# A change to a kernel

A Trainium2 kernel in Tile. Each change is traced through the code before it is run; then its result is given, and at the end why.

## The inputs

From the reference program:

~~~python
D_MODEL = 1024
BATCH = 1
SEQ = 512
DEPTH = 1
DEC_BATCH = 8
DEC_SEQ = 4
PAST_LEN = 4096
PAGE_SIZE = 128
D_RNN = D_MODEL
N_LRU_BLOCKS = 8
LRU_BLOCK = D_RNN // N_LRU_BLOCKS
CONV_LRU = 4
LRU_C = 8.0
N_HEADS = 8
N_KV = 2
HEAD_DIM = D_MODEL // N_HEADS
WINDOW = 128
N_BUCKETS = 32
MAX_EXACT = N_BUCKETS // 2
MAX_DISTANCE = 128
D_FF = 4 * D_MODEL
CONV_FF = 3
EPS = 1e-6
Q_COLS = N_HEADS * HEAD_DIM
KV_COLS = N_KV * HEAD_DIM
IN_COLS = D_RNN + Q_COLS + 2 * KV_COLS + 2 * D_MODEL
kernel_name = "hawk_swa_sink_convffn_step"
_drawn_inputs = setup_inputs
def setup_inputs(seed: int = 0) -> dict:
    key = jax.random.key(seed)
    ks = jax.random.split(key, 32)
    nrm = lambda k, shape, s: s * jax.random.normal(k, shape, jnp.float32)
    u = jax.random.uniform(ks[20], (DEPTH, D_RNN), jnp.float32, 0.9, 0.999)
    sa = u ** (1.0 / LRU_C)
    return {
        "x_prompt": nrm(ks[0], (BATCH, SEQ, D_MODEL), 1.0),
        "x_sample": nrm(ks[1], (DEC_BATCH, DEC_SEQ, D_MODEL), 1.0),
        "state_lru_h": nrm(ks[2], (DEPTH, DEC_BATCH, D_RNN), 0.5),
        "state_lru_conv": nrm(ks[3], (DEPTH, DEC_BATCH, CONV_LRU - 1, D_RNN), 1.0),
        "cache_win_k": nrm(ks[4], (DEPTH, DEC_BATCH, WINDOW, N_KV, HEAD_DIM), 1.0),
        "cache_win_v": nrm(ks[5], (DEPTH, DEC_BATCH, WINDOW, N_KV, HEAD_DIM), 1.0),
        "state_ffn_conv": nrm(ks[6], (DEPTH, DEC_BATCH, CONV_FF - 1, 2 * D_FF), 1.0),
        "norm_mix_pre": 1.0 + nrm(ks[7], (DEPTH, D_MODEL), 0.05),
        "norm_mix_post": 1.0 + nrm(ks[8], (DEPTH, D_MODEL), 0.05),
        "norm_ffn_pre": 1.0 + nrm(ks[9], (DEPTH, D_MODEL), 0.05),
        "norm_ffn_post": 1.0 + nrm(ks[10], (DEPTH, D_MODEL), 0.05),
        "w_in": nrm(ks[11], (DEPTH, D_MODEL, IN_COLS), D_MODEL ** -0.5),
        "conv_lru_w": nrm(ks[12], (DEPTH, CONV_LRU, D_RNN), CONV_LRU ** -0.5),
        "conv_lru_b": nrm(ks[13], (DEPTH, D_RNN), 0.01),
        "lru_wr": nrm(ks[14], (DEPTH, N_LRU_BLOCKS, LRU_BLOCK, LRU_BLOCK), LRU_BLOCK ** -0.5),
        "lru_br": nrm(ks[15], (DEPTH, D_RNN), 0.1),
        "lru_wi": nrm(ks[16], (DEPTH, N_LRU_BLOCKS, LRU_BLOCK, LRU_BLOCK), LRU_BLOCK ** -0.5),
        "lru_bi": nrm(ks[17], (DEPTH, D_RNN), 0.1),
        "lru_lambda": jnp.log(sa) - jnp.log1p(-sa),
        "w_lru_o": nrm(ks[18], (DEPTH, D_RNN, D_MODEL), D_RNN ** -0.5),
        "w_attn_o": nrm(ks[19], (DEPTH, Q_COLS, D_MODEL), Q_COLS ** -0.5),
        "w_out": nrm(ks[21], (DEPTH, D_MODEL, D_MODEL), D_MODEL ** -0.5),
        "attn_sink": nrm(ks[22], (DEPTH, N_HEADS), 1.0),
        "rel_bias": nrm(ks[23], (N_BUCKETS, N_HEADS), 0.5),
        "w_up": nrm(ks[24], (DEPTH, D_MODEL, 2 * D_FF), D_MODEL ** -0.5),
        "ffn_conv_w": nrm(ks[25], (DEPTH, CONV_FF, 2 * D_FF), CONV_FF ** -0.5),
        "ffn_conv_b": nrm(ks[26], (DEPTH, 2 * D_FF), 0.01),
        "w_down": nrm(ks[27], (DEPTH, D_FF, D_MODEL), D_FF ** -0.5),
    }
def setup_inputs(seed=0):
    import zlib
    import numpy as np
    out = dict(_drawn_inputs(seed))
    spreads = {}
    factors = {'ffn_conv_b': 6.958}
    for name, (base, spread) in spreads.items():
        noise = np.random.default_rng([zlib.crc32(name.encode()), seed]).standard_normal(out[name].shape)
        drawn = base * np.exp(spread * noise) if base else spread * noise
        out[name] = __import__('jax').numpy.asarray(drawn.astype(out[name].dtype))
    for name, factor in factors.items():
        out[name] = (out[name] * factor).astype(out[name].dtype)
    return out
~~~

## The kernel

This version passes the check below. Parts that the changes do not touch are left out, as marked.

~~~python
import math
from contextlib import ExitStack
import numpy as np
import concourse.bass as bass
import concourse.tile as tile
from concourse import mybir
from concourse.masks import make_identity
from concourse._compat import with_exitstack
F32 = mybir.dt.float32
F32R = mybir.dt.float32r
AF = mybir.ActivationFunctionType
ALU = mybir.AluOpType
AX = mybir.AxisListType
P = 128
D = 1024
KD = D // P
# ... lines 17 to 112 left out
def hawk_step(ctx, tc, I, O):
# ... lines 114 to 132 left out
    def RAW(name):
        return rp.tile([P, D], F32, tag="raw", name=name)
# ... lines 135 to 150 left out
    def stt(out, a, s_, b, op0, op1):
        dve.scalar_tensor_tensor(out=out, in0=a, scalar=s_, in1=b, op0=op0, op1=op1)
    side, now, serial, late, last, mids, after, taps = [], [0], [0], [], [], [], [], []
    def start_at(t, gen):
        serial[0] += 1
        side.append([t, serial[0], gen])
    def sides():
        for e in sorted((e for e in side if e[0] <= now[0]), key=lambda e: e[:2]):
            try:
                e[0] = now[0] + (next(e[2]) or 1)
            except StopIteration:
                side.remove(e)
    def tick(target=0, dt=1):
        now[0] += dt
# ... lines 165 to 170 left out
        for f in parts_ if now[0] < TURNED else parts_[::-1]:
# ... lines 172 to 285 left out
    def step(key, X, a, done, target=None, look=2, quick=False):
# ... lines 287 to 290 left out
        elif quick:
            mmhalf(ps, key, X, a, range(4))
            now[0] += 0.5
# ... lines 294 to 314 left out
        t0, n, src = TOK[i]
# ... lines 316 to 350 left out
    def newton_rstd(r, v, s_, sq):
        act.activation(r, sq, AF.Abs_reciprocal_sqrt, scale=1.0 / D, bias=epst)
        dve.tensor_scalar(v, sq, 1.0 / D, EPS, ALU.mult, ALU.add)
        mul(s_, r, r)
        stt(s_, s_, -0.5, v, ALU.mult, ALU.mult)
        stt(r, s_, 1.5, r, ALU.add, ALU.mult)
# ... lines 357 to 378 left out
    def hsplit(k, a, ps):
        g = pv[:, G_PRE + k:G_PRE + k + 1]
        act.activation(h.get(k, a, 0), ps, AF.Copy, scale=g)
        stt(h.get(k, a, 1), ps, g, f32(h.get(k, a, 0)), ALU.mult, ALU.subtract)
# ... lines 383 to 497 left out
    strow = drp.tile([32, D], F32, name="strow")
# ... lines 499 to 503 left out
        src = strow.rearrange("r (k a c) -> a r k c", a=4, c=32)
# ... lines 505 to 584 left out
        src = rrep[hp][:, :]
# ... lines 586 to 588 left out
    def cache_shift():
        for src, dst in (("cache_win_k", "s_win_k"), ("cache_win_v", "s_win_v")):
            act.dma_start(out=O[dst][0, :, 0:WIN - DT, :, :].rearrange("b j k d -> b (j k d)"),
# ... lines 592 to 597 left out
    def split_ps(X, k, a, ps, extra=()):
        n = HALF[a][1] - HALF[a][0]
        act.activation(X.get(k, a, 0), ps[:, :n], AF.Copy)
        for dst, src in extra:
            act.copy(dst, src)
        sub(X.get(k, a, 1), ps[:, :n], f32(X.get(k, a, 0)))
    def scaled(dst, ps, a):
        lo, hi = HALF[a]
        mul(dst, ps[:, :hi - lo], rep[:, lo:hi])
# ... lines 607 to 620 left out
    def k_done(kv, a, ps):
# ... lines 622 to 626 left out
        else:
            kt = SM(f"klast{kv}", [P, P])
            last.append(lambda: split_ps(K, kv, a, t, [(kn[:, kv, :], t[:, 256:288]), (kt, t[:, 128:256])]))
            start_at(now[0] + 2, k_out(kv, kt))
# ... lines 631 to 643 left out
    def v_done(kv, a, ps):
# ... lines 645 to 649 left out
        if a == 1:
            act.copy(vn[:, kv, :], v[:, SEQ:NT])
            start_at(now[0] + 1, v_tok(kv, v))
# ... lines 653 to 675 left out
    def attn_unit(hp, n):
# ... lines 677 to 691 left out
        stt(s3, ps[:, 0:2 * w].rearrange("p (h j) -> p h j", h=2), rq[:, n:n + 1], btab[hp][:, :, 2 * WIN - w:2 * WIN],
# ... lines 693 to 695 left out
        softmax_b(s3, 2, *se)
        yield
        blocks = tq.tile([P, 512], F32, tag="q", name=f"pb{hp}_{n}")[:, 0:2 * w]
        dve.transpose(blocks.rearrange("p (b x q) -> p b x q", b=4, q=32),
                      s[:, 0:2 * w].rearrange("p (x b k) -> p b x k", b=4, k=32))
        rows = drp.tile([P, 2 * w], F32, name=f"pd{hp}_{n}")
        nc.sync.dma_start(out=rows, in_=blocks)
        yield
        pt = tq.tile([P, 512], F32, tag="q", name=f"pt{hp}_{n}")[:, 0:2 * w]
        src = rows.rearrange("(a k) (b x) -> b k a x", a=4, b=4)
        for b in range(4):
            nc.sync.dma_start(out=pt[32 * b:32 * b + 32].rearrange("p (a x) -> p a x", a=4), in_=src[b])
        yield 3
        tH, tL = T(f"tH{hp}_{n}", F32R), T(f"tL{hp}_{n}", F32R)
        act.activation(tH[:, 0:2 * w], pt, AF.Copy)
        sub(tL[:, 0:2 * w], pt, f32(tH[:, 0:2 * w]))
        yield
        if n % 2 == 0:
            pvps[hp] = PX(f"pvp{hp}_{np_}")
        pvp = pvps[hp]
        o = pvp[:, (n % 2) * 256:(n % 2 + 1) * 256]
        for ch in range(nk):
            vh, vl = (V.t[kv][z][:, k0 + ch * P:k0 + (ch + 1) * P] for z in range(2))
            th, tl = (x[:, 0:2 * w].rearrange("p (y c q) -> p c y q", c=nk, q=32)[:, ch] for x in (tH, tL))
            mm(o, vh, th, ch == 0, False)
            mm(o, vl, th, False, False)
            mm(o, vh, tl, False, ch == nk - 1)
        if n % 2 == 1:
            yield
            parts_ = []
            for j in range(2):
                hd = 2 * hp + j
                if np_ == 0:
                    A.alloc(hd)
                src = pvp.rearrange("p (y h q) -> p y h q", h=2, q=32)[:, :, j, :]
                oh, ol = (A.get(hd, 0, z) if np_ == 0 else A.t[hd][z][:, 256:512] for z in range(2))
                oh, ol = (x.rearrange("p (y q) -> p y q", q=32) for x in (oh, ol))
                act.activation(oh, src, AF.Copy)
                parts_.append((ol, src, oh))
            for ol, src, oh in parts_:
                sub(ol, src, f32(oh))
    vnt = cp.tile([NKV * NS, HD], F32, name="vnt")
    pso = [None]
    def sample_rows():
        px = PX("pkn")
        pe.transpose(px[:64, 0:P], kn.rearrange("p k n -> p (k n)"), ident)
        pe.transpose(px[:64, P:2 * P], vn.rearrange("p k n -> p (k n)"), ident)
        yield
        knt = SM("knt", [NKV * NS, HD])
        dve.tensor_copy(knt, px[:64, 0:P])
        dve.tensor_copy(vnt, px[:64, P:2 * P])
        for t_, dst in ((knt, "s_win_k"), (vnt, "s_win_v")):
            for kv in range(NKV):
                pool.dma_start(out=O[dst][0, :, WIN - DT:WIN, kv, :], in_=t_[kv * NS:(kv + 1) * NS, :])
        yield
    def sample_attn(g):
        kcT = []
        kb = RAW(f"cache_win_k{g}")
        src = I["cache_win_k"][0, 4 * g:4 * g + 4].rearrange("b (e j) k (a d) -> a k j (b e) d", e=4, a=4)
        for kv in range(NKV):
            for a in range(4):
                nc.sync.dma_start(out=kb[32 * a:32 * a + 32, 512 * kv:512 * kv + 512].rearrange("p (x d) -> p x d", d=32),
                                  in_=src[a, kv])
        vraw = RAW(f"cache_win_v{g}").rearrange("p (b x) -> p b x", b=4)
        nc.sync.dma_start(out=vraw, in_=I["cache_win_v"][0, 4 * g:4 * g + 4].rearrange("b j k d -> j b (k d)"))
        yield 2
        kb4 = kb.rearrange("p (k b x) -> p k b x", k=NKV, b=4)
        for half in range(2):
            kt = S(f"kcT{g}{half}")
            dve.transpose(kt[:, 0:512].rearrange("p (b k x) -> p k b x", b=2, k=NKV), kb4[:, :, 2 * half:2 * half + 2, :])
            kcT.append(kt)
        yield
        ps = PX(f"pss{g}")
        qg = qs[:, 4 * g:4 * g + 4, :, :].rearrange("p b h t -> p (b h t)")
        mm(ps[:, 2 * WIN:SKEY], qg, kn.rearrange("p k n -> p (k n)"), True, True)
        for b in range(4):
            mm(ps[32 * b:32 * b + 32, 0:2 * WIN], qs[:, 4 * g + b, :, :].rearrange("p h t -> p (h t)"),
               kcT[b // 2][:, (b % 2) * 256:(b % 2) * 256 + 256], True, True)
        yield
        s = T(f"ss{g}")
# ... lines 776 to 782 stand in the diff
        pe.transpose(px[:, 0:P], s[:, 0:P], ident)
        pe.transpose(px[:, P:2 * P], s[:, P:2 * P], ident)
        pe.transpose(px[:64, 2 * P:3 * P], s[:, 2 * P:SKEY], ident)
        yield
        pt = T(f"spt{g}")
        dve.tensor_copy(pt[:, 0:2 * P], px[:, 0:2 * P])
        dve.tensor_copy(pt[:64, 2 * P:3 * P], px[:64, 2 * P:3 * P])
        yield
        po = PX(f"pso{g}")
        mm(po[:, 0:HD], pt[:64, 2 * P:3 * P], vnt, True, False)
        for kv in range(NKV):
            for b in range(4):
                mm(po[32 * b:32 * b + 32, 0:HD], pt[:, kv * P + 32 * b:kv * P + 32 * b + 32],
                   vraw[:, b, kv * HD:(kv + 1) * HD], False, kv == NKV - 1)
        yield
        so = T(f"so{g}")[:, 0:HD]
        dve.tensor_copy(so, po[:, 0:HD])
        yield
        px = PX(f"psot{g}")
        pe.transpose(px[:, 0:P], so, ident)
        yield
        ov = px[:, 0:P].rearrange("p (b h t) -> p b h t", b=4, h=NH)
        parts_ = [[A.t[hd][z][:, SEQ + 16 * g:SEQ + 16 * g + 16].rearrange("p (b t) -> p b t", b=4) for z in range(2)]
                  for hd in range(NH)]
        for hd, (oh, ol) in enumerate(parts_):
            act.activation(oh, ov[:, :, hd, :], AF.Copy)
        yield
        for hd, (oh, ol) in enumerate(parts_):
            sub(ol, ov[:, :, hd, :], f32(oh))
    stage = cp.tile([P, KD, 64], F32, name="stage")
    pool.memset(stage, 0.0)
    L = Full("l", HALF2)
    xrt, xc, rg, lt_t = {}, {}, {}, {}
    def xr_done(c, a, ps):
        if a == 0:
            xr = xrt[c] = T(f"xr{c}")
            pool.memset(xr[:, 0:3], 0.0)
            pool.tensor_copy(xr[:, SEQ + 3:SEQ + 3 + 7 * DB].rearrange("p (b i) -> p b i", b=DB)[:, :, 0:3],
                             stT[:, c, 0:24].rearrange("p (b i) -> p b i", b=DB))
            scaled(xr[:, 3:259], ps, 0)
            return
        xr = xrt[c]
        smpv = xr[:, SEQ + 3:SEQ + 3 + 7 * DB].rearrange("p (b i) -> p b i", b=DB)
        mul(xr[:, 259:515], ps[:, 0:256], rep[:, 256:512])
        mul(smpv[:, :, 3:7], ps[:, 256:288].rearrange("p (b t) -> p b t", b=DB),
            rep[:, SEQ:NT].rearrange("p (b t) -> p b t", b=DB))
        xc[c] = S(f"xc{c}")
        act.activation(xc[c][:, 0:FLAT], xr[:, 0:FLAT], AF.Identity, bias=pv[:, C_B + c:C_B + c + 1],
                       scale=pv[:, C_W + c:C_W + c + 1])
        taps.extend(lambda t=t: xr_tap(c, t) for t in range(1, 4))
    def xr_tap(c, t):
        xr = xrt[c]
        wv = pv[:, C_W + 8 * t + c:C_W + 8 * t + c + 1]
        stt(xc[c][:, 0:FLAT], xr[:, t:t + FLAT], wv, xc[c][:, 0:FLAT], ALU.mult, ALU.add)
        if t < 3:
            return
        smpv = xr[:, SEQ + 3:SEQ + 3 + 7 * DB].rearrange("p (b i) -> p b i", b=DB)
        pool.tensor_copy(stage[:, c, 0:3], xr[:, SEQ:SEQ + 3])
        pool.tensor_copy(stage[:, c, 3:27].rearrange("p (b i) -> p b i", b=DB), smpv[:, :, 4:7])
    def gates(c):
        xH, xL = T(f"xcH{c}", F32R), T(f"xcL{c}", F32R)
        act.activation(xH[:, 0:FLAT], xc[c][:, 0:FLAT], AF.Copy)
        sub(xL[:, 0:FLAT], xc[c][:, 0:FLAT], f32(xH[:, 0:FLAT]))
        rg[c] = cp.tile([P, SLOT], F32, name=f"rg{c}") if c < RG_APART else S(f"rg{c}")
        yield
        pss = []
        for z in range(2):
            wh, wl = (wunits[2 * wpos["wg", c // 4] + z][j][:, c % 4, :] for j in range(2))
            for a in range(2):
                f0 = slice(a * (FLAT // 2), (a + 1) * (FLAT // 2))
                ps = PX(f"pg{z}{a}_{c}")
                o = ps[:, :FLAT // 2]
                mm(o, wh, xH[:, f0], True, False)
                mm(o, wh, xL[:, f0], False, False)
                mm(o, wl, xH[:, f0], False, True)
                pss.append(ps)
        yield
        ig = T(f"ig{c}")
        for z, bcol, dst in ((0, C_BR, rg[c]), (1, C_BI, ig)):
            for a in range(2):
                f0 = slice(a * (FLAT // 2), (a + 1) * (FLAT // 2))
                act.activation(dst[:, f0], pss[2 * z + a][:, :FLAT // 2], AF.Sigmoid, bias=pv[:, bcol + c:bcol + c + 1])
        yield
        mul(xc[c][:, 0:FLAT], ig[:, 0:FLAT], xc[c][:, 0:FLAT])
    def lru_exp(c):
# ... lines 868 to 874 left out
        stt(t1, a2, 1.0, r_t, ALU.add, ALU.mult)
# ... lines 876 to 897 left out
    def lru_states():
# ... lines 899 to 903 left out
        for dst, r0, g, n in (("p_lru_conv", 0, 0, 3), ("s_lru_conv", 3, 0, 24), ("p_lru_h", 27, 0, 1), ("s_lru_h", 0, 1, 8)):
            d_ = O[dst][0] if dst.endswith("h") else O[dst][0].rearrange("b i d -> (b i) d")
# ... lines 906 to 946 left out
    def gate_done(dst, c, name, raw):
        def f(a, ps):
            lo, hi = HALF[a]
            if a == 0:
                dst[c] = S(f"{name}{c}")
            scaled(dst[c][:, lo:hi], ps, a)
            if a == 1 and not raw:
                start_at(now[0] + 1, once(gate_later, dst, c))
        return f
    def gate_later(dst, c):
        act.activation(dst[c][:, 0:NT], dst[c][:, 0:NT], AF.Sigmoid)
    for c in range(8):
        for a in range(2):
            step(("in", 28 + c), h, a, gate_done(sg, c, "ga", True), look=1 if now[0] + 1 >= GATES[0] else 2)
        start_at(GATES[0] + c + 1, once(gate_later, sg, c))
        for a in range(2):
            step(("in", c), h, a, lambda a, ps, c=c: xr_done(c, a, ps), look=1 if now[0] + 1 >= GATES[0] else 2)
# ... lines 964 to 968 left out
    for c in range(8):
        for a in range(2):
            step(("ao", c), A, a, ao_done(c), look=1 if now[0] + 1 <= GATES[3] + 2 else 2)
    for c in range(8):
        raw = 75 + 2 * c > GATES[7] + 1 and c < 7
        for a in range(2):
            step(("in", 20 + c), h, a, gate_done(gl, c, "gl", raw), look=1 if now[0] + 1 <= GATES[7] + 2 else 2)
        if raw:
            start_at(SCANS[7] + c - 1, once(gate_later, gl, c))
    start_at(now[0] + 8, lru_states())
# ... lines 979 to 983 left out
    start_at(now[0] + 3, x_again())
# ... lines 985 to 1000 left out
    def total(accs, n, nm):
        ps = PX("pst_" + nm)
        for z, acc in enumerate(accs):
            mm(ps[:, :n], ones, acc[:, :n], z == 0, z == len(accs) - 1)
        return ps
    def root_table(ps, n, nm):
        y, w = (T(f"{x}_{nm}")[:, :n] for x in ("ry", "rw"))
        act.activation(y, ps[:, :n], AF.Abs_reciprocal_sqrt, scale=1.0 / D, bias=epst)
        act.activation(w, y, AF.Square, scale=1.0 / 32.0)
        return y, w
    def root_newton(ps, n, y, w):
        stt(w, ps[:, :n], D * EPS, w, ALU.add, ALU.mult)
        stt(ps[:, :n], w, -3.0, y, ALU.add, ALU.mult)
        return ps
    def sq_sum(acc, src, n, first, nm):
        if first:
            act.activation(acc[:, :n], src, AF.Square)
        else:
            sq = T("sq_" + nm)
            act.activation(sq[:, :n], src, AF.Square)
            add(acc[:, :n], acc[:, :n], sq[:, :n])
# ... lines 1022 to 1048 left out
    def norm_chain(a, acc):
        lo, hi = HALF2[a]
        n = hi - lo
        with tc.high_priority(offset=HP):
            ps = total([acc], n, f"m{a}")
        yield YS[a]
        with tc.high_priority(offset=HP):
# ... lines 1056 to 1063 left out
            for c in range(0 if a else 8):
                m_ = mt[c][:, lo:hi]
                stt(m_, m_, pvn[:, G_POST + c:G_POST + c + 1], rep[:, :n], ALU.mult, ALU.mult)
                pool.tensor_tensor(out=x1_(c), in0=x1_(c), in1=m_, op=ALU.add)
                sq_sum(acc2, x1_(c), n, c == 0, f"x{a}_{c}")
            for g in range(6 if a else 0):
                for c in range(2 * g, 2 * g + 2) if g < 4 else ():
                    m_ = mt[c][:, lo:hi]
                    stt(m_, m_, pvn[:, G_POST + c:G_POST + c + 1], rep[:, :n], ALU.mult, ALU.mult)
# ... lines 1073 to 1084 left out
        with tc.high_priority(offset=HP):
# ... lines 1086 to 1089 left out
            def normed(c, dst):
                stt(dst, x1[c][:, lo:hi], pvn[:, G_FPRE + c:G_FPRE + c + 1], rep[:, :n], ALU.mult, ALU.mult)
# ... lines 1092 to 1126 left out
            for k in range(2):
                sub(first(k), first(k), second(k))
                stt(t2[k], first(k), -1.0, second(2 + k), ALU.mult, ALU.subtract)
# ... lines 1130 to 1146 left out
    def out_done(c, acc):
        def f(a, ps):
# ... lines 1149 to 1151 left out
            sq_sum(acc, mt[c][:, lo:hi], n, c == 0, f"wo{a}_{c}")
# ... lines 1153 to 1157 left out
    def ffn_prev():
        src = I["state_ffn_conv"].rearrange("o b i (m n) -> (o b i m) n", n=D)
        src = src.rearrange("(r g) (c a d) -> a r (g c) d", g=4, a=4, d=32)
        rows = [S(f"sf_rows{kk}")[:, 0:512] for kk in range(2)]
        for kk in range(2):
            for a in range(4):
                nc.sync.dma_start(out=rows[kk][32 * a:32 * a + 32].rearrange("p (x d) -> p x d", d=32),
                                  in_=src[a][:, 16 * kk:16 * kk + 16])
        yield 3
        for kk in range(2):
            dve.transpose(sf_groups(2 * kk, 2 * kk + 2), rows[kk])
# ... lines 1169 to 1196 left out
    units += [x[:3] for x in plan if x[0] == "s" or x[3] == 0 or x[:3] + (0,) in held] + [("dl", k, kk) for kk in range(2) for k in range(CH)]
# ... lines 1198 to 1258 left out
        src, hl = source(key), []
# ... lines 1260 to 1269 left out
        hl, src = usplit[key]
# ... lines 1271 to 1291 left out
    start_at(now[0] + 1, ffn_prev())
    for a in range(2):
        acc = T(f"acc{a}")
        for c in range(8):
            step(("out", c), M, a, out_done(c, acc), target=upto(("out", c), 1, 3), quick=True)
            if a == 1 and c >= 3:
                ahead(c - 2, 0)
        start_at(now[0] + NSTART[a], norm_chain(a, acc))
# ... lines 1300 to 1325 left out
    def tap(j, t):
# ... lines 1327 to 1330 left out
        else:
            y = yt[j][:, 0:FLATU]
            stt(y, u[:, t:t + FLATU], fv[:, 64 * t + j:64 * t + j + 1], y, ALU.mult, ALU.add)
    yt, zt = {}, {}
    F = Full("f")
    def glu(p_, stage_):
# ... lines 1337 to 1339 left out
        elif stage_ == 1:
            bv = fv[:, 192 + p_:193 + p_]
            z = zt[p_] = T(f"z{p_}")
            stt(z[:, 0:SEQ], yv[:, 0:SEQ], bv, yg[:, 0:SEQ], ALU.add, ALU.mult)
            vv = [samples(y_)[:, :, 0:4] for y_ in (yv, yg)]
            stt(z[:, SEQ:NT].rearrange("p (b t) -> p b t", b=DB), vv[0], bv, vv[1], ALU.add, ALU.mult)
# ... lines 1346 to 1468 left out
    xrows = drp.tile([2 * P, D], F32, name="xrows")
    def x1_turn(c):
# ... lines 1471 to 1475 left out
        dst = xrows.rearrange("(y q) (k a d) -> k a q y d", q=32, a=4, d=32)
        src = t_[:, 256:512].rearrange("p (y d) -> p y d", d=32)
        for a in range(4):
            nc.sync.dma_start(out=dst[c, a], in_=src[32 * a:32 * a + 32])
# ... lines 1480 to 1483 left out
    def rows2(buf, rows, nm):
        dr = drp.tile([P, D], F32, name=f"{nm}_blocks")
        nc.sync.dma_start(out=dr, in_=buf)
        src = dr.rearrange("(a q) (b x) -> b q a x", a=4, b=4)
        for b in range(4):
            nc.sync.dma_start(out=rows[32 * b:32 * b + 32].rearrange("q (a x) -> q a x", a=4), in_=src[b])
        r = rows.rearrange("p (a i c d) -> p i c a d", a=4, i=2, c=4)
        return [r[:, i] for i in range(2)]
    def by_block(ap):
        return ap.rearrange("p (c a d) -> p c a d", a=4, d=32)
    def ffn_states(g0, g1):
        os_ = O["s_ffn_conv"].rearrange("o b i (m n) -> (o b i m) n", n=D)
        os_ = os_.rearrange("(r g) (c a d) -> a r (g c) d", g=4, a=4, d=32)
        n = 256 * (g1 - g0)
        o1 = S(f"ffn_rows_s{g0}")
        dve.transpose(o1[:, 0:n], sf_groups(g0, g1))
        yield 0.5
        for a in range(4):
            pool.dma_start(out=os_[a][:, 8 * g0:8 * g1], in_=o1[32 * a:32 * a + 32, 0:n].rearrange("p (x d) -> p x d", d=32))
        yield 0.5
        if g1 < 4:
            return
        op = O["p_ffn_conv"].rearrange("o b i (m n) -> (o b i m) n", n=D)
        op = op.rearrange("r (j s a d) -> a s r j d", s=2, a=4, d=32)
        o2 = S("ffn_rows_p")
        dve.transpose(o2[:, 0:P], stage_p.rearrange("p c r m -> p (c r m)"))
        yield 0.5
        for a in range(4):
            for s_ in range(2):
                z = 32 * a + 16 * s_
                pool.dma_start(out=op[a][s_], in_=o2[z:z + 16, 0:P].rearrange("p (j d) -> p j d", j=4))
            yield 0.5
    consumed(0, 0)
    order_ = ExitStack()
    order_.enter_context(tc.manual_schedule(engines={act.engine, dve.engine}))
    for z in range(0, len(early), 2):
        for u in range(2):
            for j in early[z:z + 2]:
                plain("e", j, u, 0)
                slot(1, 0, nearly, True)
    at[0], s_ = nearly - AHEAD, 0
    for j in early:
        for u in range(2):
            plain("e", j, u, 1)
            s_ += 1
            slot(s_ <= AHEAD, 0 if s_ == AHEAD else 1)
    for i, x in enumerate(plan):
        more[0] = min(4, max(0, i - len(plan) + LASTS))
        if x[0] == "s":
            pair(*x[1:])
            slot(1, int(x[1:] != (31, ENDS[-1])))
            wide[0] = int(x[1:] == (31, ENDS[-1]))
        elif x[0] == "q":
            plain(*x)
            slot(x[3])
        else:
            _, q, c, a = x
            down(q, c, a, down_done(q, c))
            slot(a)
        if x[0] == "s" and x[2] == "a11" and x[1] in XTURNS:
            start_at(now[0] + 1, x1_turn(XTURNS.index(x[1])))
        if i == len(plan) - 8:
            start_at(now[0] + 1, x1_again())
            start_at(now[0] + 3, ffn_states(3, 4))
        for g0, g1, p_ in ((0, 2, 19), (2, 3, 27)):
            if x == ("s", p_, "a22"):
                start_at(now[0] + 3, ffn_states(g0, g1))
    yp, ys = O["y_p"][0], O["y_s"].rearrange("b t d -> (b t) d")
    sq7 = {}
    def finish_b(acc):
        lo, hi = HALF[1]
        n = hi - lo
        ps = total([acc, sq7], n, "o1")
        yield FB[0]
        rep = root_newton(ps, n, *root_table(ps, n, "o1"))
        for c in range(8):
            f_ = ft[c][:, lo:hi]
            stt(f_, f_, pvn[:, G_FPOST + c:G_FPOST + c + 1], rep[:, :n], ALU.mult, ALU.mult)
            pool.tensor_tensor(out=f_, in0=f_, in1=x1r[c][:, lo:hi], op=ALU.add)
            if c % 2:
                yield 0.5
                for z in (c - 3, c - 2) + ((6, 7) if c == 7 else ()):
                    if z >= 0:
                        y_blocks(z)
    yb = {}
    def samples_out():
# ... lines 1570 to 1576 stand in the diff
        dve.transpose(yb["s"][:, 32 * c:32 * c + 32], ft[c][:, SEQ:NT])
        if c > 3:
            return
        o = yb["p"][:, 0:512].rearrange("p (b c d) -> p c b d", b=4, c=4)
        dve.transpose(o[:, c], ft[c][:, 2 * P:3 * P].rearrange("p (b q) -> p b q", b=4))
        if c == 3:
            dst = yp[2 * P:3 * P, 0:512].rearrange("(b q) (c a d) -> a b q c d", b=4, a=4, d=32)
            src = yb["p"][:, 0:512].rearrange("p (b c d) -> p b c d", b=4, c=4)
            for a in range(4):
                for b in range(4):
                    nc.sync.dma_start(out=dst[a, b], in_=src[32 * a:32 * a + 32, b])
    def rows_t(i, kks=(0, 1)):
        t0, nn, _ = TOK[i]
        o = RAW(f"yo{i}")
        for kk in kks:
            px = PX(f"pyo{i}_{kk}")
            for j in range(4):
                pe.transpose(px[:nn, j * P:(j + 1) * P], ft[4 * kk + j][:, t0:t0 + nn], ident)
            act.copy(o[:nn, kk * 512:(kk + 1) * 512], px[:nn, :])
        cols = slice(512 * kks[0], 512 * kks[-1] + 512)
        return lambda q=nc.sync: q.dma_start(out=yp[t0:t0 + nn, cols], in_=o[:nn, cols])
    sq7 = T("sq7")
    frow, fgs = {}, {}
    tbuf = {}
    def block_turn(z):
        if z == 0:
            tbuf[0] = RAW("fblock")
        blocks2(tbuf[0], z, ft[z][:, 0:2 * P])
        if z == 3:
            frow[0, 0], frow[1, 0] = rows2(tbuf[0], RAW("frows"), "f")
    def last_done(c, acc):
        def f(a, ps):
            lo, hi = HALF[a]
            n = hi - lo
            f_ = ft[c][:, lo:hi]
            add(f_, f_, ps[:, :n])
            sq = sq7 if c == 7 else acc if c == 0 else T(f"sq_ft{a}_{c}")
            act.activation(sq[:, :n], f_, AF.Square)
            for x in TURNS.get(c, ()):
                block_turn(x)
            if 0 < c < 7:
                add(acc[:, :n], acc[:, :n], sq[:, :n])
        return f
    def turned():
        px = PX("pfo")
        for j in range(4):
            pe.transpose(px[:, j * P:(j + 1) * P], ft[4 + j][:, 0:P], ident)
        row = T("frow0_1")[:, 0:512]
        frow[0, 1] = by_block(row)
        later(1, act.copy, row, px)
    ssq = SM("ssq", [P, 2, 3], "ssq")
    dve.memset(ssq, 0.0)
    def tokens(i, kk):
        ps = PM(f"ptok{i}_{kk}")
        t = slice(i * P, (i + 1) * P)
        for k in range(CH):
            wh, wl = (usplit["dl", k, kk][j].rearrange("p k n -> p (k n)") for j in range(2))
            fh, fl = (F.t[QL * CH + k][j][:, t] for j in range(2))
            mm(ps, fh, wh, k == 0, False)
            mm(ps, fl, wh, False, False)
            mm(ps, fh, wl, False, k == CH - 1)
        return ps
    def tokens_done(i, kk, ps):
        fr = T(f"fr{i}_{kk}")[:, 0:512]
        add(by_block(fr), frow[i, kk], by_block(ps[:, 0:512]))
        jk = T(f"jk{i}_{kk}")[:, 0:512]
# ... lines 1643 to 1649 stand in the diff
    def rstd(i):
        add(ssq[:, i, 0:1], ssq[:, i, 0:1], ssq[:, i, 1:2])
        st = SM(f"nst_t{i}", [P, 3], "nst_t")
        v, r, s_ = (st[:, z:z + 1] for z in range(3))
        newton_rstd(r, v, s_, ssq[:, i, 0:1])
        return r
    def ends(z):
        ps = PM(f"pend{z}")
        o = ps[:, 0:256]
        for k in range(CH):
            wh, wl = (usplit["dl", k, 1][j].rearrange("p k n -> p (k n)")[:, 256 * z:256 * z + 256]
                      for j in range(2))
            fh, fl = (F.t[QL * CH + k][j][:, P:2 * P] for j in range(2))
            pe.matmul(o, fh, wh, start=k == 0, stop=False, skip_group_check=True)
            if k == 0:
                for j in range(2):
                    pe.matmul(ps[:, j * P:(j + 1) * P], ft[4 + 2 * z + j][:, P:2 * P], ident, start=False, stop=False,
                              skip_group_check=True)
            pe.matmul(o, fl, wh, start=False, stop=False, skip_group_check=True)
            pe.matmul(o, fh, wl, start=False, stop=k == CH - 1, skip_group_check=True)
        return o
    def ends_square(z, o):
        act.activation(T(f"jke{z}")[:, 0:256], o, AF.Square, accum_out=ssq[:, 1, 1 + z:2 + z])
    def ends_gain(z, o):
        mul(fgs[1, 1][:, 256 * z:256 * z + 256], o, gpost[:, 512 + 256 * z:768 + 256 * z])
    def tokens_out(i, r, z):
        o = fgs[i, z]
        stt(o, o, r, xtok[i, z], ALU.mult, ALU.add)
        return lambda: nc.sync.dma_start(out=yp[i * P:(i + 1) * P, z * 512:(z + 1) * 512], in_=o)
    acc = T("acc31")
    gpost = RAW("gpost")
    nc.sync.dma_start(out=gpost, in_=I["norm_ffn_post"][0].partition_broadcast(P))
    for i in range(2):
        xtok[i] = RAW(f"xtok{i}")
        nc.sync.dma_start(out=xtok[i], in_=xrows[i * P:(i + 1) * P, :])
        for z in range(2):
            xtok[i, z] = xtok[i][:, 512 * z:512 * z + 512]
    order_.enter_context(tc.manual_schedule(engines={nc.sync.engine}))
    for c in range(8):
        down(QL, c, 1, last_done(c, acc))
        if c == 7:
            wide[0] = 0
# ... lines 1692 to 1698 stand in the diff
    for i, kk in ((0, 0), (0, 1), (1, 0)):
        ps = tokens(i, kk)
        if (i, kk) == (0, 0):
            slot(0)
            turned()
        slot(0)
# ... lines 1705 to 1713 stand in the diff
    st = SM("nst_t1", [P, 5], "nst_t1")
    v, r, s_, b_, h_ = (st[:, z:z + 1] for z in range(5))
    o = ends(0)
    ends_square(0, o)
    ends_gain(0, o)
    add(b_, ssq[:, 1, 0:1], ssq[:, 1, 1:2])
    dve.tensor_scalar(b_, b_, 1.0 / D, EPS, ALU.mult, ALU.add)
    dve.tensor_scalar(h_, b_, -0.5, 0.0, ALU.mult, ALU.add)
# ... lines 1722 to 1730 stand in the diff
    for f in [yo[0]] + xo:
        f()
    yo[1](act)
    flush()
    order_.close()
_INS = ["x_prompt", "x_sample", "state_lru_h", "state_lru_conv", "cache_win_k", "cache_win_v", "state_ffn_conv",
        "norm_mix_pre", "norm_mix_post", "norm_ffn_pre", "norm_ffn_post", "w_in", "conv_lru_w", "conv_lru_b",
        "lru_wr", "lru_br", "lru_wi", "lru_bi", "lru_lambda", "w_lru_o", "w_attn_o", "w_out", "attn_sink",
        "rel_bias", "w_up", "ffn_conv_w", "ffn_conv_b", "w_down"]
_OUTS = [("y_p", (1, 512, 1024)), ("y_s", (8, 4, 1024)), ("p_lru_h", (1, 1, 1024)), ("p_lru_conv", (1, 1, 3, 1024)),
         ("p_win_k", (1, 1, 128, 2, 128)), ("p_win_v", (1, 1, 128, 2, 128)), ("p_ffn_conv", (1, 1, 2, 8192)),
         ("s_lru_h", (1, 8, 1024)), ("s_lru_conv", (1, 8, 3, 1024)), ("s_win_k", (1, 8, 128, 2, 128)),
         ("s_win_v", (1, 8, 128, 2, 128)), ("s_ffn_conv", (1, 8, 2, 8192))]
def kernel(**inputs):
    import concourse.bacc as _bacc
    from concourse.bass_utils import run_bass_kernel_spmd as _run
    nc = _bacc.Bacc("TRN2", target_bir_lowering=False, num_devices=1)
    arrays, I, O = {}, {}, {}
    for name in _INS:
        a = np.ascontiguousarray(inputs[name])
        arrays[f"in_{name}_dram"] = a
        I[name] = nc.dram_tensor(f"in_{name}_dram", a.shape, mybir.dt.from_np(a.dtype), kind="ExternalInput").ap()
    for name, a in _shape_constants().items():
        arrays[f"in_{name}_dram"] = a
        I[name] = nc.dram_tensor(f"in_{name}_dram", a.shape, mybir.dt.from_np(a.dtype), kind="ExternalInput").ap()
    for i, (name, shape) in enumerate(_OUTS):
        O[name] = nc.dram_tensor(f"out_{i}_dram", shape, F32, kind="ExternalOutput").ap()
    with tile.TileContext(nc) as tc:
        hawk_step(tc, I, O)
    r = _run(nc, [arrays], core_ids=[0])
    return tuple(r.results[0][f"out_{i}_dram"] for i in range(len(_OUTS)))
~~~

## The check

Each version is built for the chip and then run in the instruction-level simulator with its race detector on. The run must end, and the outputs must be finite and agree with the reference within bounds. A version can fail by a data race, a semaphore race, a deadlock, NaN or inf, wrong values, a read of memory that it has not written, or a refusal by the build. The simulator fills memory that was never written with NaN and refuses most reads of bytes that still belong to an earlier tile. Tile gives a tile its slot at its first write; tiles of one tag take their slots in the order in which the code first writes them, while other ready work may be reordered; a deadlock over slots is found when the kernel is built.

## Change 1, to the kernel above

~~~diff
--- before.py
+++ after.py
@@ -776,7 +776,7 @@
         stt(s[:, 0:SKEY], ps[:, 0:SKEY], SCALE, biasS[:, g, :], ALU.mult, ALU.add)
         s3 = s[:, 0:SKEY].rearrange("p (o j) -> p o j", o=1)
         se = softmax_a(s3, 1, sinkr, f"smp{g}")
-        yield
+        yield 0.9
         softmax_b(s3, 1, *se)
         yield
         px = PX(f"pst{g}")
@@ -1570,7 +1570,7 @@
         src = yb["s"][:, 0:256].rearrange("p (c d) -> p c d", c=8)
         dst = ys.rearrange("q (c a d) -> a q c d", a=4, d=32)
         for a in range(4):
-            act.dma_start(out=dst[a], in_=src[32 * a:32 * a + 32])
+            pool.dma_start(out=dst[a], in_=src[32 * a:32 * a + 32])
     def y_blocks(c):
         if c == 0:
             yb["p"], yb["s"] = T("yb_p"), T("yb_s")
@@ -1643,7 +1643,7 @@
         act.activation(jk, fr, AF.Square, accum_out=ssq[:, i, kk:kk + 1])
         fg = fgs[i, kk] = T(f"fg{i}_{kk}")[:, 0:512]
         g = gpost[:, kk * 512:(kk + 1) * 512]
-        if (i, kk) == (1, 1):
+        if i:
             mul(fg, fr, g)
         else:
             pool.tensor_tensor(out=fg, in0=fr, in1=g, op=ALU.mult)
@@ -1692,7 +1692,7 @@
         if c == 5:
             act.activation(warm, epst, AF.Abs_reciprocal_sqrt)
         slot()
-    start_at(now[0] + 0.5, finish_b(acc))
+    start_at(now[0] + 1, finish_b(acc))
     for _, q, c, a in held:
         down(q, c, a, down_done(q, c))
         slot(0)
@@ -1705,9 +1705,9 @@
         tokens_done(i, kk, ps)
         if (i, kk) == (0, 1):
             r0 = rstd(0)
-            samples_out()
     while todo or side:
         slot(0)
+    samples_out()
     for z in range(2):
         tokens_out(0, r0, z)()
     fgs[1, 1] = T("fg1_1")[:, 0:512]
@@ -1722,9 +1722,9 @@
     o = ends(1)
     ends_square(1, o)
     act.activation(r, ssq[:, 1, 2:3], AF.Abs_reciprocal_sqrt, scale=1.0 / D, bias=b_)
+    stt(v, ssq[:, 1, 2:3], -0.5 / D, h_, ALU.mult, ALU.add)
     ends_gain(1, o)
     yo = [rows_t(3), rows_t(2, (1,))]
-    stt(v, ssq[:, 1, 2:3], -0.5 / D, h_, ALU.mult, ALU.add)
     stt(s_, r, r, v, ALU.mult, ALU.mult)
     stt(r, s_, 1.5, r, ALU.add, ALU.mult)
     xo = [tokens_out(1, r, z) for z in range(2)]
~~~

### Trace

1. The hunks in order.
   - `yield 0.9` replaces `yield` between `softmax_a` and `softmax_b` in `sample_attn`; it touches the resume time of the side entry.
   - `samples_out` issues its four output DMAs from `pool` instead of `act`; it touches `yb["s"]` and `y_s`.
   - In `tokens_done`, `if i:` sends the gain multiply of (1,0) to `mul`.
   - `finish_b` starts at `now[0] + 1` instead of +0.5; it touches PX `pst_o1`, the T tables and `yb`.
   - `samples_out()` moves behind `while todo or side`.
   - `stt(v, ...)` moves in front of `ends_gain(1, o)`.

2. Does 0.9 break `sample_attn`? `sides` sets `e[0] = now[0] + (next(e[2]) or 1)` and resumes where `e[0] <= now[0]`. From now = 50 the entry becomes 50.9; at 51 it runs, as an entry of 51 would, only sorted ahead of entries holding 51. The following bare `yield` gives 52, as before. What moves is the order of `softmax_b` against other generators in one tick. It works on `s3` and `se`, which this generator alone holds, and the transposes `px` still come one yield later. If a tick is a half, 50.9 also waits until 51. The bodies of `softmax_a` and `softmax_b` are left out; no printed line makes another generator depend on their order.

3. Is the Pool DMA legal? The source is SBUF partitions 32a to 32a+31, viewed as 8 runs of 32 floats; the destination is DRAM with q as dim 0. Both are F32, so there is no cast, and partitions come only from dim 0. The Trainium skill's DMA page lets GpSimd issue plain DMAs. The rows land in `y_s` columns c·128 + a·32 + d, unchanged. Four DMAs, a = 0..3, write disjoint columns, so their lack of mutual order does no harm. Tile tracks the read of `yb["s"]` after the DVE transposes.

4. Who writes `yb["s"]` before the moved read? `y_blocks(c)` writes columns 32c to 32c+31 for c = 0..7. In `finish_b`, c=1 gives z=-2,-1 (nothing), c=3 gives 0,1, c=5 gives 2,3, and c=7 gives 4,5,6,7. All 256 columns are written before the generator ends. The loop runs while `side` is not empty, so `finish_b` has ended when `samples_out()` is traced, whatever the extra half tick does. This closes the delay and the move together.

5. Does starting at +1 hurt `total([acc, sq7])`? It reads what `last_done` squares; a later start can only put that read further behind the writer. `rep` lives in `ps` of PX, while `turned` takes another PX buffer. `gates` fills four PX tiles before any is read, so likely at least four exist; `pst_o1` and `pfo` fit together.

6. Does the longer life of `yb_s` cause a slot cycle? Before, its last reader was traced ahead of `fr1_0`, `jk1_0` and `fg1_0`; now it follows them. ACT and DVE keep traced order, so those tiles must find slots without waiting for this DMA if the last DVE transposes into `yb_s` are traced behind them. Live T tiles then include `yb_s`, `fg0_0`, `fg0_1`, `frow0_1` at most briefly, and the three new ones, with `acc31`, `sq7` and possibly `yb_p` retired. The count of T slots and the tag of `ft` are in left-out lines, so the sum cannot be formed. Before the change `yb_s` was already held over the fr, jk and fg tiles of i=0, so the growth is one tile at one point. This stays open as a small risk.

7. Is `mul` for (1,0) sound? `fr` is written on DVE by `add`, `g` is a slice of `gpost` loaded by DMA, and `fg` is fresh SBUF; all are F32 `[P, 512]`. The product is the same. `fgs[1, 1]` is still made by `ends_gain`, since (1,1) is never passed here. The reader `tokens_out(1, r, 0)` comes later.

8. Does the moved `stt(v, ...)` read ready data? `ssq[:, 1, 2:3]` comes from `ends_square(1, o)`, in front; `h_` comes from `tensor_scalar` earlier. `v` is its own column of `st`, and `ends_gain` touches neither. Its user `stt(s_, r, r, v, ...)` stays behind. The skill's vector page warns that same-engine read-after-write needs a semaphore; Tile supplies those waits.

9. Weighing: no printed line gives a race or wrong value. The riskiest new access is the Pool DMA read of `yb["s"]`, closed by `while todo or side` draining `finish_b`. What remains is slot pressure in T, which would show as a deadlock at build. The forecast is a pass.

Verdict before the run: it passes the check (chance of passing: 80 in 100).

### Result

The version passed the check.

## Why change 1 passed

A near version read memory that it had not written, or went out of bounds:

~~~text
RuntimeError: Attempt to read data for sbuf tensor yb_s_13500 (id: 1859) accessed memory that's potentially conflicting with
  - sq_ft1_1_13315 (line 132, id: 1848)
~~~

From that version to this one:

~~~diff
--- before.py
+++ after.py
@@ -1706,7 +1706,7 @@
         if (i, kk) == (0, 1):
             r0 = rstd(0)
-            samples_out()
     while todo or side:
         slot(0)
+    samples_out()
     for z in range(2):
         tokens_out(0, r0, z)()
~~~

The rule comes from the message and the code: most reads of a tile may come only after the bytes read have been written under its name. `samples_out` reads `yb["s"][:, 0:256]`. Those bytes are written in eight pieces of 32 columns by `dve.transpose(yb["s"][:, 32 * c:32 * c + 32], ...)`, called from `finish_b`. Its c=3 trip issues pieces 0 and 1, c=5 issues 2 and 3, and c=7 issues 4 to 7, with `yield 0.5` between trips.

The passing version calls `samples_out()` after `while todo or side: slot(0)`. An unfinished generator stays in `side`, so all eight pieces are traced before the DMAs.

The near version has the later start, `now[0] + 1`, but calls `samples_out()` right after `rstd(0)`. Its message says that a read of `yb_s_13500` met bytes still belonging to `sq_ft1_1_13315`. Likely the c=7 trip had not been traced, so some columns still held the earlier tile. Tile can order a read only behind writes already traced. The original kernel had the same early call but started `finish_b` at `now[0] + 0.5`, which evidently let the transposes come first. Which pieces were missing cannot be counted, since `slot` is left out.

On a chip. No chip run of this version is shown, and a pass in the simulator leaves that open.

The trace in hindsight. Step 4 decided it: it listed the pieces for c=1, 3, 5 and 7 and closed the read with `while todo or side`. Recounting gives 256 columns, as stated. Step 6 rested on left-out lines: that `yb_s` "was already held over the fr, jk and fg tiles of i=0" depends on when `finish_b` reaches c=3, which is not printed. Step 5's claim that `pst_o1` and `pfo` "fit together" was also partly a guess, since other PX holders are unseen. The pass settles both doubts for this build: no slot deadlock arose. The trace did not ask what the later start would do with the old call position, the case the near version shows failing.

To carry over. When a change delays a generator that writes a tile, or moves a reader of that tile, check that every written piece is traced before the reader, and look for a loop that drains the generator first.
